# A change to a kernel

A Trainium2 kernel in Tile for eight cores. Each change is traced through the code before it is run; then its result is given, and at the end why.

## The inputs

From the reference program:

~~~python
D_MODEL = 1024
BATCH = 1
SEQ = 1024
DEPTH = 1
N_MEM = 256
ATTN_HEADS = 8
ATTN_KV_HEADS = 2
ATTN_HEAD_DIM = 64
ATTN_WIDTH = ATTN_HEADS * ATTN_HEAD_DIM
ATTN_KV_WIDTH = ATTN_KV_HEADS * ATTN_HEAD_DIM
WINDOW = 128
BLOCK = 128
RET_HEADS = 4
RET_HEAD_DIM = 128
RET_WIDTH = RET_HEADS * RET_HEAD_DIM
RET_CHUNK = 128
MIX_WIDTH = ATTN_WIDTH + RET_WIDTH
IN_COLS = ATTN_WIDTH + 2 * ATTN_KV_WIDTH + 4 * RET_WIDTH
XA_HEADS = 4
XA_HEAD_DIM = D_MODEL // XA_HEADS
D_FF = -(-(8 * D_MODEL) // (3 * 256)) * 256
ROPE_THETA = 10000.0
EPS = 1e-6
kernel_name = "hybrid_swa_retention_memxattn_block"
_drawn_inputs = setup_float32
def setup_float32(seed: int = 0) -> dict:
    key = jax.random.key(0)
    ks = jax.random.split(key, 24)
    f32 = jnp.float32
    def w(k, shape, fan_in):
        return jax.random.normal(k, shape, f32) * (fan_in ** -0.5)
    def gain(k, n):
        return 1.0 + 0.05 * jax.random.normal(k, (DEPTH, n), f32)
    base = 1.0 - jnp.exp2(-5.0 - jnp.arange(RET_HEADS, dtype=f32))
    base_logit = jnp.log(base / (1.0 - base))
    return {
        "x": jax.random.normal(ks[0], (BATCH, SEQ, D_MODEL), f32),
        "mem": jax.random.normal(ks[1], (BATCH, N_MEM, D_MODEL), f32),
        "norm_mix_pre": gain(ks[2], D_MODEL),
        "norm_mix_post": gain(ks[3], D_MODEL),
        "w_in": w(ks[4], (DEPTH, D_MODEL, IN_COLS), D_MODEL),
        "attn_sink": 0.5 * jax.random.normal(ks[5], (DEPTH, ATTN_HEADS), f32),
        "attn_out_norm": gain(ks[6], ATTN_WIDTH),
        "ret_decay_fwd": base_logit[None] + 0.1 * jax.random.normal(ks[7], (DEPTH, RET_HEADS), f32),
        "ret_decay_bwd": base_logit[None] + 0.1 * jax.random.normal(ks[8], (DEPTH, RET_HEADS), f32),
        "ret_gn": gain(ks[9], RET_WIDTH),
        "w_out": w(ks[10], (DEPTH, MIX_WIDTH, D_MODEL), MIX_WIDTH),
        "norm_xa_pre": gain(ks[11], D_MODEL),
        "norm_xa_post": gain(ks[12], D_MODEL),
        "norm_mem": gain(ks[13], D_MODEL),
        "xa_wq": w(ks[14], (DEPTH, D_MODEL, D_MODEL), D_MODEL),
        "xa_wkv": w(ks[15], (DEPTH, D_MODEL, 2 * D_MODEL), D_MODEL),
        "xa_wo": w(ks[16], (DEPTH, D_MODEL, D_MODEL), D_MODEL),
        "norm_ffn_pre": gain(ks[17], D_MODEL),
        "norm_ffn_post": gain(ks[18], D_MODEL),
        "ffn_w_gu": w(ks[19], (DEPTH, D_MODEL, 2 * D_FF), D_MODEL),
        "ffn_w_down": w(ks[20], (DEPTH, D_FF, D_MODEL), D_FF),
    }
def setup_float32(seed=0):
    import zlib
    import numpy as np
    out = dict(_drawn_inputs(seed))
    spreads = {}
    factors = {'attn_sink': 8.0, 'ret_gn': 2.868}
    for name, (base, spread) in spreads.items():
        noise = np.random.default_rng([zlib.crc32(name.encode()), seed]).standard_normal(out[name].shape)
        drawn = base * np.exp(spread * noise) if base else spread * noise
        out[name] = __import__('jax').numpy.asarray(drawn.astype(out[name].dtype))
    for name, factor in factors.items():
        out[name] = (out[name] * factor).astype(out[name].dtype)
    return out
def setup_inputs():
    return {k: jnp.asarray(v).astype(jnp.bfloat16) for k, v in setup_float32(0).items()}
~~~

## The kernel

This version passes the check below.

~~~python
import numpy as np
import ml_dtypes
import concourse.bass as bass
from concourse import mybir
from concourse.libnrt import (
    PhysicalAddress,
    get_dma_mask_from_physical,
    logical_to_physical_core_id,
)
BF = mybir.dt.bfloat16
F32 = mybir.dt.float32
ACT = mybir.ActivationFunctionType
OP = mybir.AluOpType
AX = mybir.AxisListType
POOL = mybir.EngineType.Pool
GROUP = [list(range(8))]
NEG = -30000.0
EPS = 1e-6
WINDOW = 3
def input_shard_spec():
    return {
        "x": (None, "core_a", None),
        "ffn_w_down": (None, "hbm", None),
    }
def half_table():
    out = np.zeros((2, 128, 2308), np.float32)
    q = np.arange(128)[:, None]
    j = np.arange(128)[None, :]
    none = np.full((128, 128), NEG)
    for half in range(2):
        pos = np.arange(half * 512, half * 512 + 512, dtype=np.float32)
        for n, d in enumerate((64, 128)):
            inv = (10000.0 ** (-np.arange(0, d, 2, dtype=np.float32) / d)).astype(np.float32)
            ang = inv[:, None] * pos[None, :]
            reps = 128 // (d // 2)
            out[half, :, n * 1024 : n * 1024 + 512] = np.tile(np.cos(ang), (reps, 1))
            out[half, :, n * 1024 + 512 : n * 1024 + 1024] = np.tile(np.sin(ang), (reps, 1))
        out[half, :, 2048:2176] = none if half == 0 else np.where(j >= q, 0.0, NEG)
        out[half, :, 2176:2304] = none if half == 1 else np.where(j <= q, 0.0, NEG)
        out[half, :, 2304:2308] = (1, 0, 1, 1) if half else (0, 1, 512, -1)
    return out
def const_table():
    q = np.arange(128)[:, None]
    j = np.arange(128)[None, :]
    rots = []
    for d in (64, 128):
        r = np.zeros((128, 128), np.float32)
        for i in range(128):
            if i % d < d // 2:
                r[i + d // 2, i] = -1.0
            else:
                r[i - d // 2, i] = 1.0
        rots.append(r)
    return np.concatenate(
        [
            np.eye(128),
            rots[0],
            rots[1],
            np.where(j >= q, 0.0, NEG),
            np.where(j <= q, 0.0, NEG),
        ],
        axis=1,
    ).astype(np.float32)
def core_of(arm, rank):
    base = arm.logical - arm.logical % 8
    phys = logical_to_physical_core_id((base + rank) % 128, int(arm) // 128, trn_type="TRN2")
    pa = PhysicalAddress.from_phys(phys)
    assert pa.rid == arm.pa.rid
    return pa, get_dma_mask_from_physical(arm.pa.phys % 128, phys)
def split_mask(mask, parts, k):
    engines = [e for e in range(16) if mask >> e & 1]
    n = len(engines) // parts
    return sum(1 << e for e in engines[k * n : (k + 1) * n])
def point_to_point(tc, cc, *plans):
    for arm in tc.SwitchCoreId([POOL], n=256):
        rank = arm.logical % 8
        for n, plan in enumerate(plans):
            transfers = []
            for peer, share, shares, pieces in plan(rank):
                pa, mask = core_of(arm, peer)
                transfers.append(
                    bass.RemoteDMATransfer(
                        dma_engine_mask=split_mask(mask, shares, share),
                        pieces=[
                            ([src], [bass.Dst(dst, rid=pa.rid, pnc=pa.pnc, write_sem=cc.sems[n].sem)])
                            for src, dst in pieces
                        ],
                    )
                )
            cc.remote_dma_fused(transfers)
def kernel(tc, ins, outs):
    nc = tc.nc
    out = outs[0]
    V, S, G, T, SP = nc.vector, nc.scalar, nc.gpsimd, nc.tensor, nc.sync
    d_half = nc.inline_tensor(half_table().astype(ml_dtypes.bfloat16), name="half_tab")
    d_cb = nc.inline_tensor(const_table().astype(ml_dtypes.bfloat16), name="const_b")
    NC = const_table().shape[1]
    pid = SP.partition_id()
    i4 = pid % 4
    half = pid // 4
    par = pid % 2
    with (
        tc.sbuf_pool(name="w", bufs=1) as W,
        tc.sbuf_pool(name="t", bufs=2) as WK,
        tc.sbuf_pool(name="p3", bufs=3) as PP,
        tc.psum_pool(name="pa", bufs=4) as PA,
        tc.psum_pool(name="pb", bufs=4) as PB,
        tc.manual_schedule(engines={mybir.EngineType.PE, mybir.EngineType.Activation, mybir.EngineType.DVE}),
    ):
        def wt(name, shape, dt=BF, tag=None):
            return W.tile(shape, dt, name=name, tag=tag or name)
        after = mybir.DependencyInfo(mybir.DependencyClass.Sync, mybir.DependencyReason.DATA)
        bulk = []
        def load(dst, src):
            inst = SP.dma_start(out=dst, in_=src)
            if len(bulk) >= WINDOW:
                tc.add_manual_dep(inst.ins, bulk[-WINDOW].ins.name, after, reason="bulk window")
            bulk.append(inst)
        vr = wt("vr", [8, 128])
        S.dma_start(out=vr[:], in_=ins["norm_mix_pre"][0, :].rearrange("(k p) -> k p", p=128))
        cb = wt("cb", [128, NC])
        x_sb = [wt(f"x{b}", [128, 1024], tag=f"e{b}") for b in range(4)]
        for b in range(4):
            SP.dma_start(out=x_sb[b][:], in_=ins["x"][0, b * 128 : (b + 1) * 128, :])
        dec = wt("dec", [128, 2])
        S.dma_start(out=cb[:], in_=d_cb[:, :])
        ident, rotA, rotR, mL, mR = (cb[:, n * 128 : (n + 1) * 128] for n in range(5))
        w_in = ins["w_in"][0].rearrange("(k p) c -> p k c", p=128)
        w1 = wt("w1", [128, 8, 832], tag="wo")
        htab = wt("htab", [128, 2308], tag="x2")
        def part(n, dst):
            SP.dma_start(out=w1[:, :, dst : dst + 128], in_=w_in[:, :, bass.ds(i4 * 128 + (768 + 512 * n), 128)])
        SP.dma_start(out=w1[:, :, 0:128], in_=w_in[:, :, bass.ds(i4 * 128, 128)])
        SP.dma_start(out=w1[:, :, 128:192], in_=w_in[:, :, bass.ds((i4 // 2) * 64 + 512, 64)])
        SP.dma_start(out=dec[:, 0:1], in_=ins["ret_decay_fwd"][0:1, bass.ds(i4, 1)].broadcast_to([128, 1]))
        SP.dma_start(out=dec[:, 1:2], in_=ins["ret_decay_bwd"][0:1, bass.ds(i4, 1)].broadcast_to([128, 1]))
        SP.dma_start(out=htab[:], in_=d_half[bass.ds(half, 1), :, :].rearrange("o p c -> p (o c)"))
        sink = wt("sink", [128, 2])
        SP.dma_start(out=sink[:], in_=ins["attn_sink"][0:1, bass.ds(i4 * 2, 2)].broadcast_to([128, 2]))
        SP.dma_start(out=w1[:, :, 640:704], in_=w_in[:, :, bass.ds((i4 // 2) * 64 + 640, 64)])
        part(2, 704)
        part(1, 384)
        part(0, 256)
        part(3, 512)
        vr2 = wt("vr2", [29, 128])
        for n, name in enumerate(("norm_xa_pre", "norm_mem", "norm_ffn_pre")):
            SP.dma_start(out=vr2[8 * n : 8 * n + 8, :], in_=ins[name][0, :].rearrange("(k p) -> k p", p=128))
        SP.dma_start(out=vr2[24:28, :], in_=ins["attn_out_norm"][0, :].rearrange("(k p) -> k p", p=128))
        SP.dma_start(out=vr2[28:29, :], in_=ins["ret_gn"][0:1, bass.ds(i4 * 128, 128)])
        mem_sb = [wt(f"mem{b}", [128, 1024], tag=f"e{8 + b}") for b in range(2)]
        for b in range(2):
            load(mem_sb[b][:], ins["mem"][0, b * 128 : (b + 1) * 128, :])
        wkv = wt("wkv", [128, 8, 256], tag="x1")
        w_kv = ins["xa_wkv"][0].rearrange("(k p) c -> p k c", p=128)
        load(wkv[:, :, 0:128], w_kv[:, :, bass.ds(pid * 128, 128)])
        load(wkv[:, :, 128:256], w_kv[:, :, bass.ds(pid * 128 + 1024, 128)])
        def big(name, src, k, cols, tag=None):
            t = wt("w_" + name, [128, k, cols], tag=tag)
            view = src.rearrange("(k p) c -> p k c", p=128)
            for a in range(k):
                load(t[:, a, :], view[:, a, :])
            return t
        w_out = big("out", ins["w_out"][0], 8, 1024, tag="wout")
        x_own = wt("x_own", [128, 1024])
        load(x_own[:], ins["x"][0, bass.ds(i4 * 128, 128), :])
        nwb = {}
        def rowvec(name):
            nwb[name] = wt("b_" + name, [128, 1024])
            load(nwb[name][:], ins[name][0:1, :].broadcast_to([128, 1024]))
        rowvec("norm_mix_post")
        wgu = wt("wgu", [128, 8, 2, 1408])
        gu = ins["ffn_w_gu"][0].rearrange("(k p) c -> p k c", p=128)
        def load_gu(lo, n):
            for part_ in range(2):
                for k in range(0, 8, 2):
                    load(
                        wgu[:, k : k + 2, part_, lo : lo + n],
                        gu[:, k : k + 2, bass.ds(par * 1408 + (2816 * part_ + lo), n)],
                    )
        wq_b = big("q1", ins["xa_wq"][0, 512:1024, :], 4, 1024, tag="wqb")
        load_gu(0, 384)
        S.preload_act_table_set("natural_log_exp_and_others")
        zero = wt("zero", [128, 512])
        V.memset(zero[:], 0.0)
        def warm(n):
            ps = PA.tile([128, 512], F32, name="warm", tag="a")
            for _ in range(n):
                T.matmul(ps[:], zero[:, 0:128], zero[:], start=True, stop=True)
        qz = wt("qz", [128, 2, 512])
        neg_half = wt("neg_half", [128, 4], F32)
        G.memset(neg_half[:], -0.5)
        epsc = wt("epsc", [128, 1], F32)
        G.memset(epsc[:], EPS)
        G.memset(qz[64:128, 0, :], 0.0)
        G.memset(qz[0:64, 1, :], 0.0)
        kL, kR = wt("kL", [128, 128]), wt("kR", [128, 128])
        vL, vR = wt("vL", [128, 64]), wt("vR", [128, 64])
        for t in (kL, kR, vL, vR):
            G.memset(t[:], 0.0)
        ext = wt("ext", [128, 128])
        dist = wt("dist", [128, 896], F32, tag="tmp")
        G.iota(dist[:], [[1, 896]], base=-384, channel_multiplier=-1, allow_small_or_imprecise_dtypes=True)
        posq = wt("posq", [128, 512], F32, tag="xp")
        G.iota(posq[:], [[1, 512]], base=0, channel_multiplier=0, allow_small_or_imprecise_dtypes=True)
        posk = wt("posk", [128, 4], F32)
        G.iota(posk[:], [[128, 4]], base=0, channel_multiplier=1, allow_small_or_imprecise_dtypes=True)
        warm(12)
        def row_square(src, part, name, on_act=True):
            junk = WK.tile([128, 1024], BF, name="junk")
            ssq = wt("q_" + name, [128, 1], F32)
            if on_act:
                S.activation(junk[:, part], src[:, part], ACT.Square, scale=1.0 / 32, accum_out=ssq[:])
            else:
                V.scalar_tensor_tensor(junk[:, part], src[:, part], 1.0 / 1024, src[:, part], OP.mult, OP.mult, accum_out=ssq[:])
            return ssq
        def pow_rstd(mean_sq, name):
            r2 = wt(name + "p", [128, 1], F32)
            G.tensor_tensor(r2[:], mean_sq[:], neg_half[:, 0:1], OP.pow)
            return r2
        def row_scale(src, r, name, tag):
            o = wt("n_" + name, [128, 1024], tag=tag)
            V.tensor_scalar(o[:], src[:], r[:], None, OP.mult)
            return o
        vps = PA.tile([128, 8], BF, name="vps", tag="a")
        T.transpose(vps[:], vr[0:8, :], ident[0:8, 0:8])
        vc1 = wt("vc1", [128, 8], F32)
        xT = wt("xT", [128, 8, 512], tag="wqa")
        row, half0, half1 = slice(0, 1024), slice(0, 512), slice(512, 1024)
        q_x0 = row_square(x_sb[0], row, "x0")
        S.activation(q_x0[:], q_x0[:], ACT.Ln, bias=epsc[:])
        S.activation(q_x0[:], q_x0[:], ACT.Exp, scale=-0.5)
        q_x1 = row_square(x_sb[1], row, "x1", False)
        V.tensor_scalar(q_x1[:], q_x1[:], EPS, None, OP.add)
        r_x1 = pow_rstd(q_x1, "x1")
        q_x2 = row_square(x_sb[2], row, "x2")
        G.tensor_scalar(q_x2[:], q_x2[:], EPS, None, OP.add)
        r_x2 = pow_rstd(q_x2, "x2")
        xn = [row_scale(x_sb[0], q_x0, "x0", "e4"), row_scale(x_sb[1], r_x1, "x1", "e5")]
        q_x3 = row_square(x_sb[3], half0, "x3")
        q_x3b = row_square(x_sb[3], half1, "x3b", False)
        V.tensor_copy(vc1[:], vps[:])
        V.scalar_tensor_tensor(q_x3[:], q_x3[:], EPS, q_x3b[:], OP.add, OP.add)
        r_x3 = pow_rstd(q_x3, "x3")
        nc_mix = vc1[:, 0:8]
        xn.append(row_scale(x_sb[2], r_x2, "x2", "e6"))
        def x_turn(b, pair):
            for k in range(8):
                T.transpose(pair[k // 4][:, k % 4, b % 2 * 128 : b % 2 * 128 + 128], xn[b][:, k * 128 : (k + 1) * 128], ident)
        def x_out(b2, pair, ks):
            for k in ks:
                dst = xT[:, k, b2 * 256 : b2 * 256 + 256]
                if k < 4:
                    V.tensor_scalar(dst, pair[0][:, k, :], nc_mix[:, k : k + 1], None, OP.mult)
                else:
                    S.activation(dst, pair[1][:, k - 4, :], ACT.Copy, scale=nc_mix[:, k : k + 1])
        xps = [[PA.tile([128, 4, 256], BF, name="xps", tag="a") for _ in range(2)] for _ in range(1)]
        x_turn(0, xps[0])
        x_turn(1, xps[0])
        x_out(0, xps[0], (0, 4, 5, 6, 7))
        xps.append([PA.tile([128, 4, 256], BF, name="xps", tag="a") for _ in range(2)])
        xn.append(row_scale(x_sb[3], r_x3, "x3", "e7"))
        x_out(0, xps[0], (1, 2, 3))
        x_turn(2, xps[1])
        x_turn(3, xps[1])
        x_out(1, xps[1], range(8))
        V.tensor_copy(w1[:, :, 192:256], w1[:, :, 128:192])
        ab = wt("ab", [128, 2], F32)
        V.tensor_scalar(ab[:], dec[:], -1.0, None, OP.mult)
        V.tensor_tensor(ab[:], ab[:], dec[:], OP.min)
        S.activation(ab[:], ab[:], ACT.Exp)
        S.activation(ab[:], ab[:], ACT.Ln, bias=1.0)
        lg = wt("lg", [128, 2], F32)
        V.tensor_scalar(lg[:], dec[:], 0.0, None, OP.min)
        hf = wt("hf", [128, 4], F32)
        V.tensor_copy(hf[:], htab[:, 2304:2308])
        V.tensor_tensor(lg[:], lg[:], ab[:], OP.subtract)
        lgf, lgb = lg[:, 0:1], lg[:, 1:2]
        far = wt("far", [128, 4], F32)
        own = wt("own", [128, 4], F32)
        for t, first, second in ((own, hf[:, 1:2], hf[:, 0:1]), (far, hf[:, 0:1], hf[:, 1:2])):
            V.tensor_tensor(t[:, 0:1], lgf, first, OP.mult)
            V.scalar_tensor_tensor(t[:, 0:1], lgb, second, t[:, 0:1], OP.mult, OP.add)
            V.tensor_scalar(t[:, 1:3], hf[:, 2:4], t[:, 0:1], None, OP.mult)
        V.tensor_tensor(own[:, 3:4], own[:, 1:2], own[:, 0:1], OP.subtract)
        nlb = wt("nlb", [128, 1], F32)
        V.tensor_scalar(nlb[:], lgb, -1.0, None, OP.mult)
        everything = slice(0, 128)
        def proj(c0, parts=1):
            ps = PA.tile([128, 512], F32, name="z", tag="a")
            w = 512 // parts
            for p_ in range(parts):
                for k in (4, 0, 5, 1, 6, 7, 2, 3):
                    T.matmul(ps[:, p_ * w : p_ * w + w], w1[:, k, c0 : c0 + 128], xT[:, k, p_ * w : p_ * w + w], start=(k == 4), stop=(k == 3))
            return ps
        def rope_copy(ps, scale, tab, eng):
            z = WK.tile([128, 512], BF, name="zsb")
            S.activation(z[:], ps[:], ACT.Copy, scale=scale)
            t1 = WK.tile([128, 512], BF, name="rt1")
            eng.tensor_tensor(t1[:], z[:], htab[:, tab : tab + 512], OP.mult)
            return z, t1
        def rope_rot(z, rot):
            rp = PA.tile([128, 512], F32, name="zr", tag="a")
            T.matmul(rp[:], rot, z[:], start=True, stop=True)
            return rp
        def rope_add(t1, rp, tab, outs_):
            t2 = WK.tile([128, 512], BF, name="rt2")
            V.tensor_tensor(t2[:], rp[:], htab[:, tab + 512 : tab + 1024], OP.mult)
            for rows, o in outs_:
                V.tensor_tensor(o, t1[rows, :], t2[rows, :], OP.add)
        rv = wt("rv", [128, 4, 128])
        v_own = wt("v_own", [128, 4, 64])
        def v_pair(b2):
            vp = PA.tile([128, 2, 192], F32, name="vp", tag="a")
            for bb in range(2):
                b = b2 * 2 + bb
                for k in range(8):
                    T.matmul(vp[:, bb, :], xT[:, k, b * 128 : (b + 1) * 128], w1[:, k, 640:832], start=(k == 0), stop=(k == 7))
            return vp
        def v_copy(b2, vp):
            S.activation(v_own[:, b2 * 2 : b2 * 2 + 2, :], vp[:, :, 0:64], ACT.Copy)
            S.activation(rv[:, b2 * 2 : b2 * 2 + 2, :], vp[:, :, 64:192], ACT.Copy)
        def transposed_start(sizes, pool, tag):
            begun, k = [], 0
            for n in sizes:
                ps = pool.tile([128, n, 128], F32, name="hps", tag=tag)
                T.matmul(ps[:].rearrange("p a b -> p (a b)"), zero[:, 0:128], zero[:, 0 : n * 128], start=True, stop=False)
                begun.append((list(range(k, k + n)), ps))
                k += n
            return begun
        def transposed_add(x_b, begun):
            for ks, ps in begun:
                for k in ks:
                    T.matmul(ps[:, k - ks[0], :], x_b[:, k * 128 : (k + 1) * 128], ident, start=False, stop=False)
        arow = wt("arow", [128, 4, 128])
        def keys(blk):
            return kL[:] if blk < 0 else kR[:] if blk > 3 else kT[:, blk * 128 : (blk + 1) * 128]
        def values(blk):
            return vL[:] if blk < 0 else vR[:] if blk > 3 else v_own[:, blk, :]
        def scores(b, top=True):
            rowL = htab[:, 2048:2176] if b == 0 else mL
            rowR = hRs if b == 3 else mRs
            nm = PP.tile([128, 2], F32, name="nm")
            srs = []
            for h in range(2):
                sr = PB.tile([128, 512], F32, name="sr", tag="b")
                q = qz[:, h, b * 128 : (b + 1) * 128]
                T.matmul(sr[:, 0:128], q, keys(b - 1), start=True, stop=False)
                T.matmul(sr[:, 0:128], ident, rowL, start=False, stop=True)
                T.matmul(sr[:, 128:256], q, keys(b), start=True, stop=True)
                T.matmul(sr[:, 256:385], ident, rowR[:, h, :], start=True, stop=False)
                T.matmul(sr[:, 256:384], q, keys(b + 1), start=False, stop=True)
                if top:
                    minus_max(sr, nm, h)
                srs.append(sr)
            p = PP.tile([128, 2, 385], BF, name="p")
            den = PP.tile([128, 2], F32, name="den")
            return srs, nm, p, den
        def minus_max(sr, nm, h):
            V.tensor_reduce(nm[:, h : h + 1], sr[:, 0:385], AX.X, OP.max, negate=True)
        def exps(srs, nm, p, den, heads=(0, 1)):
            for h in heads:
                S.activation(p[:, h, :], srs[h][:, 0:385], ACT.Exp, bias=nm[:, h : h + 1], accum_out=den[:, h : h + 1])
            return p, den
        def turn(p, den, on_act):
            return turn_end(turn_start(p), den, on_act)
        def turn_start(p, pool=PA, tag="a"):
            pp = pool.tile([128, 6, 128], BF, name="pp", tag=tag)
            for h in range(2):
                for kb_ in range(3):
                    T.transpose(pp[:, h * 3 + kb_, :], p[:, h, kb_ * 128 : (kb_ + 1) * 128], ident)
            return pp
        def turn_end(pp, den, on_act):
            pT = WK.tile([128, 6, 128], BF, name="pT")
            V.reciprocal(den[:], den[:])
            if on_act:
                S.activation(pT[:], pp[:], ACT.Copy)
            else:
                V.tensor_copy(pT[:], pp[:])
            return pT
        def weigh(b, pT, den):
            op = PA.tile([128, 2, 64], F32, name="op", tag="a")
            weigh_start(b, pT, op[:])
            weigh_end(b, op[:], den)
        def weigh_start(b, pT, op):
            for h in range(2):
                for kb_ in range(3):
                    T.matmul(op[:, h, :], pT[:, h * 3 + kb_, :], values(b + kb_ - 1), start=(kb_ == 0), stop=(kb_ == 2))
        def weigh_end(b, op, den):
            V.tensor_tensor(
                arow[:, b, :].rearrange("p (h d) -> p h d", h=2), op, den[:].unsqueeze(2).broadcast_to([128, 2, 64]), OP.mult
            )
        mRs, hRs = wt("mRs", [128, 2, 129]), wt("hRs", [128, 2, 129])
        for t, m in ((mRs, mR), (hRs, htab[:, 2176:2304])):
            V.tensor_copy(t[:, :, 0:128], m.unsqueeze(1).broadcast_to([128, 2, 128]))
            V.tensor_copy(t[:, :, 128], sink[:])
        kT = wt("kT", [128, 512])
        qT_z = proj(0, 2)
        kT_z = proj(128)
        zq, t1q = rope_copy(qT_z, 0.125, 0, V)
        rpq = rope_rot(zq, rotA)
        vp0 = v_pair(0)
        rope_add(t1q, rpq, 0, [(slice(0, 64), qz[0:64, 0, :]), (slice(64, 128), qz[64:128, 1, :])])
        zk, t1k = rope_copy(kT_z, 1.0, 0, V)
        rpk = rope_rot(zk, rotA)
        v_copy(0, vp0)
        vp1 = v_pair(1)
        rope_add(t1k, rpk, 0, [(everything, kT[:])])
        v_copy(1, vp1)
        with tc.collective(replica_groups=GROUP, shared_outs=[kL[:], kR[:], vL[:], vR[:]], sems=1, stream="halo") as cc:
            def plan(rank):
                if rank < 4:
                    return [(rank + 4, 0, 1, [(kT[:, 384:512], kL[:]), (v_own[:, 3, :], vL[:])])]
                return [(rank - 4, 0, 1, [(kT[:, 0:128], kR[:]), (v_own[:, 0, :], vR[:])])]
            point_to_point(tc, cc, plan)
            cc.wait_inc(cc.sems[0], 8, acquire=[kL[:], kR[:], vL[:], vR[:]], expected_ns=6000)
        kd = wt("kd", [128, 4], F32)
        S.activation(kd[:], posk[:], ACT.Exp, bias=own[:, 3:4], scale=own[:, 2:3])
        tq = wt("tq", [128, 512])
        S.activation(tq[:], posq[:], ACT.Exp, bias=far[:, 1:2], scale=far[:, 2:3])
        dm = wt("dm", [128, 896], F32, tag="kva")
        V.tensor_scalar(dm[:], dist[:], nlb[:], None, OP.mult)
        V.scalar_tensor_tensor(dm[:], dist[:], lgf, dm[:], OP.mult, OP.min)
        rk_z = proj(384)
        vps2 = PA.tile([128, 29], BF, name="vps2", tag="a")
        T.transpose(vps2[:], vr2[:], ident[0:29, 0:29])
        vc = wt("vc", [128, 29], F32)
        V.tensor_copy(vc[:], vps2[:])
        nc_xa, nc_mem, nc_ffn = (vc[:, 8 * n : 8 * n + 8] for n in range(3))
        nc_attn = vc[:, 24:28]
        gn_c = vc[:, 28:29]
        dmask = wt("dmask", [128, 896])
        S.activation(dmask[:], dm[:], ACT.Exp)
        s1 = scores(1)
        zrk, t1rk = rope_copy(rk_z, 128.0 ** -0.5, 1024, G)
        rprk = rope_rot(zrk, rotR)
        rkT = wt("rkT", [128, 512])
        qm = wt("qm", [128, 2], F32)
        def mem_square(b):
            junk = WK.tile([128, 1024], BF, name="junk")
            S.activation(junk[:], mem_sb[b][:], ACT.Square, scale=1.0 / 32, accum_out=qm[:, b : b + 1])
        def act_rstd(dst, mean_sq):
            S.activation(dst, mean_sq, ACT.Ln, bias=epsc[:])
            S.activation(dst, dst, ACT.Exp, scale=-0.5)
        mem_square(0)
        rm = wt("rm", [128, 2], F32)
        p1, den1 = exps(*s1)
        rq_z = proj(256)
        rope_add(t1rk, rprk, 1024, [(everything, rkT[:])])
        rkp = PA.tile([128, 4, 128], BF, name="rkp", tag="a")
        for n in range(4):
            T.transpose(rkp[:, n, :], rkT[:, n * 128 : (n + 1) * 128], ident)
        zrq, t1rq = rope_copy(rq_z, 1.0, 1024, G)
        s2 = scores(2)
        dgm = wt("dgm", [128, 2, 128])
        kx = wt("kx", [128, 4, 128], tag="e5")
        for n in range(4):
            S.activation(kx[:, n, :], rkp[:, n, :], ACT.Copy, scale=kd[:, n : n + 1])
        pT1 = turn(p1, den1, False)
        rprq = rope_rot(zrq, rotR)
        p2, den2 = exps(*s2)
        rqT = wt("rqT", [128, 512])
        rope_add(t1rq, rprq, 1024, [(everything, rqT[:])])
        g_z = PA.tile([128, 512], F32, name="g_z", tag="a")
        def proj_g(ks):
            for k in ks:
                T.matmul(g_z[:], w1[:, k, 512:640], xT[:, k, :], start=(k == 0), stop=(k == 7))
        stp = PA.tile([128, 128], F32, name="stp", tag="a")
        for n in range(4):
            T.matmul(stp[:], kx[:, n, :], rv[:, n, :], start=(n == 0), stop=(n == 3))
        state = wt("state", [128, 128])
        S.activation(state[:], stp[:], ACT.Copy)
        mem_square(1)
        with tc.collective(replica_groups=GROUP, shared_outs=[ext[:]], sems=1, stream="state") as cc:
            point_to_point(tc, cc, lambda rank: [(rank ^ 4, 0, 1, [(state[:], ext[:])])])
            cc.wait_inc(cc.sems[0], 8, acquire=[ext[:]], expected_ns=6000)
        qx = wt("qx", [128, 512], tag="e4")
        G.tensor_tensor(qx[:], rqT[:], tq[:], OP.mult)
        sd = [wt(f"sd{m}", [128, 512], tag=f"e{m}") for m in range(4)]
        def decay_scores(m):
            pool, tag = ((PA, "a"), (PB, "b"))[m % 2]
            sp = pool.tile([128, 512], F32, name="sp", tag=tag)
            T.matmul(sp[:], rkT[:, m * 128 : (m + 1) * 128], rqT[:], start=True, stop=True)
            return sp
        def decayed(m, sp):
            V.tensor_tensor(sd[m][:], sp[:], dmask[:, 384 - 128 * m : 896 - 128 * m], OP.mult)
        proj_g(range(0, 2))
        weigh(1, pT1, den1)
        s0 = scores(0, False)
        minus_max(s0[0][0], s0[1], 0)
        sp0 = decay_scores(0)
        decayed(0, sp0)
        sp1 = decay_scores(1)
        p0, den0 = exps(*s0, heads=(0,))
        proj_g(range(2, 4))
        pT2 = turn(p2, den2, True)
        minus_max(s0[0][1], s0[1], 1)
        sp2 = decay_scores(2)
        decayed(1, sp1)
        exps(*s0, heads=(1,))
        act_rstd(rm[:], qm[:])
        sp3 = decay_scores(3)
        proj_g(range(4, 8))
        decayed(2, sp2)
        decayed(3, sp3)
        gt = wt("gt", [128, 512], F32)
        S.activation(gt[:], g_z[:], ACT.Exp, scale=-1.0)
        s3 = scores(3)
        S.activation(gt[:], gt[:], ACT.Ln, bias=1.0)
        for b in range(2):
            G.tensor_scalar(dgm[:, b, :], ident, rm[:, b : b + 1], None, OP.mult)
        pT0 = turn(p0, den0, False)
        yps = []
        for n2 in range(2):
            yps.append(PA.tile([128, 2, 128], F32, name="yp", tag="a"))
            for n in (2 * n2, 2 * n2 + 1):
                c = slice(n * 128, (n + 1) * 128)
                for m in range(4):
                    T.matmul(yps[n2][:, n % 2, :], sd[m][:, c], rv[:, m, :], start=(m == 0), stop=False)
                T.matmul(yps[n2][:, n % 2, :], qx[:, c], ext[:], start=False, stop=True)
        ops2 = PA.tile([128, 2, 2, 64], F32, name="op2", tag="a")
        weigh_start(2, pT2, ops2[:, 0])
        weigh_start(0, pT0, ops2[:, 1])
        x1_begin = transposed_start([4, 4], PB, "b")
        yp = lambda n: yps[n // 2][:, n % 2, :]
        S.activation(gt[:], gt[:], ACT.Exp, scale=-1.0)
        p3, den3 = exps(*s3)
        st6 = wt("st6", [128, 4, 6], F32)
        mv = wt("mv", [128, 4, 2], F32)
        for n in range(4):
            V.bn_stats(st6[:, n, :], yp(n))
        for n in range(4):
            V.bn_aggr(mv[:, n, :], st6[:, n, :])
        rs = wt("rs", [128, 4], F32)
        act_rstd(rs[:], mv[:, :, 1])
        sg = wt("sg", [128, 512], tag="e7")
        V.tensor_tensor(sg[:], gt[:], g_z[:], OP.mult)
        weigh_end(2, ops2[:, 0], den2)
        pp3 = turn_start(p3, PB, "b")
        pT3 = WK.tile([128, 6, 128], BF, name="pT")
        S.activation(pT3[:, 0:3, :], pp3[:, 0:3, :], ACT.Copy)
        nmr = wt("nmr", [128, 2], F32)
        V.scalar_tensor_tensor(nmr[:], mv[:, 2:4, 0], -1.0, rs[:, 2:4], OP.mult, OP.mult)
        yn = wt("yn", [128, 4, 128])
        for n in range(2):
            V.tensor_scalar(yn[:, n, :], yp(n), mv[:, n, 0:1], rs[:, n : n + 1], OP.subtract, OP.mult)
        for n in range(2, 4):
            S.activation(yn[:, n, :], yp(n), ACT.Identity, bias=nmr[:, n - 2 : n - 1], scale=rs[:, n : n + 1])
        transposed_add(x_own, x1_begin)
        memT = wt("memT", [128, 8, 256])
        def mem_turn(j):
            pool, tag = ((PB, "b"), (PA, "a"))[j % 2]
            ps = pool.tile([128, 2, 256], F32, name="mps", tag=tag)
            for k in range(2):
                for b in range(2):
                    c = (2 * j + k) * 128
                    T.matmul(ps[:, k, b * 128 : b * 128 + 128], mem_sb[b][:, c : c + 128], dgm[:, b, :], start=True, stop=True)
            return ps
        def mem_turn_out(j, ps):
            if j < 2:
                for k in range(2):
                    S.activation(memT[:, 2 * j + k, :], ps[:, k, :], ACT.Copy, scale=nc_mem[:, 2 * j + k : 2 * j + k + 1])
            else:
                V.tensor_tensor(
                    memT[:, 2 * j : 2 * j + 2, :], ps[:], nc_mem[:, 2 * j : 2 * j + 2].unsqueeze(2).broadcast_to([128, 2, 256]), OP.mult
                )
        mps = [mem_turn(0)]
        weigh_end(0, ops2[:, 1], den0)
        V.reciprocal(den3[:], den3[:])
        rT = wt("rT", [128, 4, 128], tag="e6")
        for n2 in range(2):
            ynp = PA.tile([128, 2, 128], BF, name="ynp", tag="a")
            for n in range(2):
                T.transpose(ynp[:, n, :], yn[:, 2 * n2 + n, :], ident)
            V.scalar_tensor_tensor(
                rT[:, 2 * n2 : 2 * n2 + 2, :], ynp[:], gn_c,
                sg[:, 256 * n2 : 256 * n2 + 256].rearrange("p (n c) -> p n c", n=2), OP.mult, OP.mult,
            )
        S.activation(pT3[:, 3:6, :], pp3[:, 3:6, :], ACT.Copy)
        weigh(3, pT3, den3)
        mps.append(mem_turn(1))
        for j in range(2):
            mem_turn_out(j, mps[j])
        for j in range(2, 4):
            mem_turn_out(j, mem_turn(j))
        arcv = wt("arcv", [128, 4, 128])
        rrcv = wt("rrcv", [128, 4, 128])
        with tc.collective(replica_groups=GROUP, shared_outs=[arcv[:], rrcv[:]], sems=2, stream="mix") as cc:
            def plan(src, dst):
                def to(rank):
                    base = rank - rank % 4
                    return [(base + (rank + s) % 4, s, 4, [(src[:, (rank + s) % 4, :], dst[:, rank % 4, :])]) for s in range(4)]
                return to
            point_to_point(tc, cc, plan(rT, rrcv), plan(arow, arcv))
            cc.wait_inc(cc.sems[0], 16, acquire=[rrcv[:]], expected_ns=5000)
            cc.wait_inc(cc.sems[1], 16, acquire=[arcv[:]], expected_ns=5000)
        kvs = wt("kvs", [128, 512])
        def mem_keys(ps, ks):
            for k in ks:
                T.matmul(ps[:], wkv[:, k, 0:128], memT[:, k, :], start=(k == 0), stop=(k == 7))
        def mem_values():
            ps = PA.tile([128, 2, 128], F32, name="mv_ps", tag="a")
            for b in range(2):
                for k in range(8):
                    T.matmul(ps[:, b, :], memT[:, k, b * 128 : (b + 1) * 128], wkv[:, k, 128:256], start=(k == 0), stop=(k == 7))
            return ps
        def kv_gather(n, ps):
            mine = kvs[:, 256 * n : 256 * n + 256]
            S.activation(mine, ps, ACT.Copy)
            with tc.collective(replica_groups=GROUP, shared_outs=[kva[:, n]], sems=1, stream=f"kv{n}") as cc:
                inc = cc.remote_dma_broadcast_einops(kva[:, n], mine, remote_sem=cc.sems[0], repeat="R p f -> S p R f")
                cc.wait_inc(cc.sems[0], inc, acquire=[kva[:, n]], expected_ns=8000)
        kva = wt("kva", [128, 2, 8, 256])
        sa = wt("sa", [128, 1], F32)
        arow_in = arcv[:].rearrange("p r c -> p (r c)")
        junk = WK.tile([128, 1024], BF, name="junk")
        sb = wt("sb", [128, 1], F32)
        S.activation(junk[:, 0:256], arow_in[:, 0:256], ACT.Square, scale=512.0 ** -0.5, accum_out=sa[:])
        V.scalar_tensor_tensor(
            junk[:, 256:512], arow_in[:, 256:512], 1.0 / 512, arow_in[:, 256:512], OP.mult, OP.mult, accum_out=sb[:]
        )
        V.tensor_scalar(sb[:], sb[:], EPS, None, OP.add)
        S.activation(sa[:], sa[:], ACT.Ln, bias=sb[:])
        S.activation(sa[:], sa[:], ACT.Exp, scale=-0.5)
        dga = wt("dga", [128, 128], tag="dg")
        V.tensor_scalar(dga[:], ident, sa[:], None, OP.mult)
        H = (slice(0, 512), slice(512, 1024))
        def rows_part(ps, n, lhs, w, ks, start, stop):
            for idx, k in enumerate(ks):
                T.matmul(ps[:], lhs(k), w(k)[:, H[n]], start=start and idx == 0, stop=stop and idx == len(ks) - 1)
        Q = tuple(slice(n * 256, (n + 1) * 256) for n in range(4))
        def bank_pair(name):
            return [PB.tile([128, 512], F32, name=name, tag="b") for _ in range(2)]
        def bank_quad(name):
            return [PB.tile([128, 256], F32, name=name, tag="b") for _ in range(4)]
        def quarter_part(ps, n, lhs, w, ks, start, stop):
            for idx, k in enumerate(ks):
                T.matmul(ps[n][:], lhs(k), w(k)[:, Q[n]], start=start and idx == 0, stop=stop and idx == len(ks) - 1)
        w_out_k = lambda k: w_out[:, k, :]
        k_ps = PA.tile([128, 256], F32, name="k_ps", tag="a")
        mem_keys(k_ps, range(6))
        mix = [pool.tile([128, 256], F32, name="mix", tag=tag) for pool, tag in ((PA, "a"), (PA, "a"), (PB, "b"), (PB, "b"))]
        for n in range(4):
            quarter_part(mix, n, lambda k: rrcv[:, k - 4, :], w_out_k, range(4, 8), True, False)
        mem_keys(k_ps, (6, 7))
        aps = PA.tile([128, 4, 128], F32, name="aps", tag="a")
        for k in range(4):
            T.matmul(aps[:, k, :], arow_in[:, k * 128 : (k + 1) * 128], dga[:], start=True, stop=True)
        aT = wt("aT", [128, 4, 128])
        for k in (0, 2):
            V.tensor_tensor(aT[:, k : k + 2, :], aps[:, k : k + 2, :], nc_attn[:, k : k + 2].unsqueeze(2).broadcast_to([128, 2, 128]), OP.mult)
        kv_gather(0, k_ps[:])
        for n in range(4):
            quarter_part(mix, n, lambda k: aT[:, k, :], w_out_k, range(4), False, True)
        mv_ps = mem_values()
        wq_h = [big("q0", ins["xa_wq"][0, 0:512, :], 4, 1024, tag="wqa"), wq_b]
        wq = lambda k: wq_h[k // 4][:, k % 4, :]
        wo = big("o", ins["xa_wo"][0], 8, 1024, tag="wo")
        rowvec("norm_xa_post")
        rowvec("norm_ffn_post")
        load_gu(384, 512)
        load_gu(896, 512)
        wd = []
        for k in range(11):
            t = wt(f"wd{k}", [128, 1024], tag=f"e{k}")
            load(t[:], ins["ffn_w_down"][0, k * 128 : (k + 1) * 128, :])
            wd.append(t)
        def quarter_stats(f, w_name, t, name):
            jk = WK.tile([128, 1024], BF, name="junk")
            ssq = wt("q_" + name, [128, 4], F32)
            s0 = wt("s_" + name, [128, 1], F32)
            for n in range(4):
                S.activation(jk[:, Q[n]], f[n][:], ACT.Square, scale=1.0 / 32, accum_out=ssq[:, n : n + 1])
                if n == 3:
                    V.tensor_tensor(s0[:], s0[:], ssq[:, 2:3], OP.add)
                V.tensor_tensor(t[:, Q[n]], f[n][:], nwb[w_name][:, Q[n]], OP.mult)
                if n == 1:
                    V.scalar_tensor_tensor(s0[:], ssq[:, 0:1], EPS, ssq[:, 1:2], OP.add, OP.add)
            return rstd_of(ssq[:, 3:4], s0, name)
        def rstd_of(rest, s0, name):
            r_ = wt("r_" + name, [128, 1], F32)
            S.activation(r_[:], rest, ACT.Ln, bias=s0[:])
            S.activation(r_[:], r_[:], ACT.Exp, scale=-0.5)
            return r_
        def row_sums(src, name, order=(0, 1)):
            jk = WK.tile([128, 1024], BF, name="junk")
            ssq = wt("q_" + name, [128, 2], F32)
            for i, n in enumerate(order):
                S.activation(jk[:, H[n]], src[:, H[n]], ACT.Square, scale=1.0 / 32, accum_out=ssq[:, i : i + 1])
                yield ssq
        def row_rstd2(ssq, name):
            s0 = wt("s_" + name, [128, 1], F32)
            V.tensor_scalar(s0[:], ssq[:, 0:1], EPS, None, OP.add)
            return rstd_of(ssq[:, 1:2], s0, name)
        def residual(f, x_old, begun, w_name, cols, dst, name, split=False):
            t = wt("t_" + name, [128, 1024], tag="tmp")
            r = quarter_stats(f, w_name, t, name)
            dg = wt("dg_" + name, [128, 128], tag="dg")
            V.tensor_scalar(dg[:], ident, r[:], None, OP.mult)
            o = wt(name, [128, 1024], F32)
            if split:
                S.activation(o[:, H[1]], t[:, H[1]], ACT.Copy, scale=r[:])
                G.tensor_tensor(o[:, H[1]], o[:, H[1]], x_old[:, H[1]], OP.add)
            for ks, ps in begun:
                for k in ks:
                    T.matmul(ps[:, k - ks[0], :], t[:, k * 128 : (k + 1) * 128], dg[:], start=False, stop=k == ks[-1])
            for j, (ks, ps) in enumerate(begun):
                if j % 2 == 0:
                    for k in ks:
                        S.activation(dst(k, k + 1), ps[:, k - ks[0] : k - ks[0] + 1, :], ACT.Copy, scale=cols[:, k : k + 1])
                else:
                    n = len(ks)
                    V.tensor_tensor(
                        dst(ks[0], ks[0] + n), ps[:], cols[:, ks[0] : ks[0] + n].unsqueeze(2).broadcast_to([128, n, 128]), OP.mult
                    )
            def rows():
                for n in range(1 if split else 2):
                    V.scalar_tensor_tensor(o[:, H[n]], t[:, H[n]], r[:], x_old[:, H[n]], OP.mult, OP.add)
                return o
            return rows
        h1T = wt("h1T", [128, 8, 128], tag="m1")
        x1_rows = residual(mix, x_own, x1_begin, "norm_mix_post", nc_xa, lambda a, b: h1T[:, a:b, :], "x1", True)
        x1 = x1_rows()
        kv_gather(1, mv_ps[:].rearrange("p b c -> p (b c)"))
        x1b = wt("x1b", [128, 1024], tag="m3")
        for n in range(2):
            G.tensor_copy(x1b[:, H[n]], x1[:, H[n]])
        h1_sums = row_sums(x1, "h1", (1, 0))
        next(h1_sums)
        q2T = wt("q2T", [128, 8, 128], tag="m2")
        r16 = wt("r16", [128, 1], F32)
        xm = wt("xm", [128, 4], F32)
        xp = wt("xp", [128, 4, 256])
        xd = wt("xd", [128, 4], F32)
        xpn = wt("xpn", [128, 4, 256])
        xpT = wt("xpT", [128, 8, 128], tag="m1b")
        xoT = wt("xoT", [128, 8, 128], tag="m2b")
        xs = {}
        qps = {}
        def query(h):
            qps[h] = PA.tile([128, 2, 128], F32, name="qps", tag="a")
            for d in range(2):
                c = 2 * h + d
                for k in range(8):
                    T.matmul(qps[h][:, d, :], wq(k)[:, c * 128 : (c + 1) * 128], h1T[:, k, :], start=(k == 0), stop=(k == 7))
        def query_pair(h):
            for n in (h, h + 1):
                qps[n] = PA.tile([128, 2, 128], F32, name="qps", tag="a")
            ks = (0, 1, 4, 5, 6, 7, 2, 3)
            steps = [(n, 0, k) for k in ks for n in (h, h + 1)] + [(n, 1, k) for n in (h, h + 1) for k in ks]
            for n, d, k in steps:
                c = 2 * n + d
                T.matmul(qps[n][:, d, :], wq(k)[:, c * 128 : (c + 1) * 128], h1T[:, k, :], start=(k == 0), stop=(k == 3))
        def query_out(h):
            S.activation(q2T[:, 2 * h : 2 * h + 2, :], qps[h][:], ACT.Copy)
        def mem_scores(h):
            xs[h] = PB.tile([128, 256], F32, name="xs", tag="b")
            for d in range(2):
                T.matmul(xs[h][:], q2T[:, 2 * h + d, :], kva[:, 0, 2 * h + d, :], start=(d == 0), stop=(d == 1))
        def mem_top(h):
            c = xm[:, h : h + 1]
            V.tensor_reduce(c, xs[h][:], AX.X, OP.max, negate=True)
            V.tensor_tensor(c, c, r16[:], OP.mult)
        def mem_exp(h):
            S.activation(xp[:, h, :], xs[h][:], ACT.Exp, bias=xm[:, h : h + 1], scale=r16[:], accum_out=xd[:, h : h + 1])
        def mem_norm(h):
            V.reciprocal(xd[:, h : h + 1], xd[:, h : h + 1])
            V.tensor_scalar(xpn[:, h, 0:128], ident, xd[:, h : h + 1], None, OP.mult)
        xpp = {}
        def mem_flip(h):
            xpp[h] = PA.tile([128, 2, 128], F32, name="xpp", tag="a")
            for m in range(2):
                T.matmul(xpp[h][:, m, :], xp[:, h, m * 128 : (m + 1) * 128], xpn[:, h, 0:128], start=True, stop=True)
        def mem_flip_out(h):
            V.tensor_copy(xpT[:, 2 * h : 2 * h + 2, :], xpp[h][:])
        xo = {}
        def mem_weigh(h):
            xo[h] = PA.tile([128, 2, 128], F32, name="xo", tag="a")
            for d in range(2):
                for m in range(2):
                    T.matmul(
                        xo[h][:, d, :], kva[:, 1, 2 * h + d, 128 * m : 128 * m + 128], xpT[:, 2 * h + m, :],
                        start=(m == 0), stop=(m == 1),
                    )
        def mem_weigh_out(h):
            S.activation(xoT[:, 2 * h : 2 * h + 2, :], xo[h][:], ACT.Copy)
        def wo_part(h, ns=range(4)):
            for n in ns:
                quarter_part(ops, n, lambda k: xoT[:, k, :], lambda k: wo[:, k, :], (2 * h, 2 * h + 1), h == 0, h == 3)
        query_pair(0)
        s_h1 = wt("s_h1", [128, 1], F32)
        q_h1 = next(h1_sums)
        query_out(0)
        V.tensor_scalar(s_h1[:], q_h1[:, 0:1], EPS, 256.0, OP.add, OP.mult)
        S.activation(r16[:], q_h1[:, 1:2], ACT.Ln, bias=s_h1[:], scale=256.0)
        S.activation(r16[:], r16[:], ACT.Exp, scale=-0.5)
        query_out(1)
        mem_scores(0)
        mem_top(0)
        query(2)
        mem_exp(0)
        query_out(2)
        mem_scores(1)
        mem_top(1)
        mem_norm(0)
        query(3)
        mem_exp(1)
        query_out(3)
        mem_scores(2)
        mem_flip(0)
        mem_top(2)
        mem_scores(3)
        mem_exp(2)
        mem_flip_out(0)
        mem_norm(1)
        mem_top(3)
        mem_weigh(0)
        mem_weigh_out(0)
        mem_exp(3)
        mem_flip(1)
        mem_flip_out(1)
        ops = bank_quad("ops")
        wo_part(0, (0, 1))
        mem_weigh(1)
        mem_weigh_out(1)
        mem_norm(2)
        mem_flip(2)
        mem_flip_out(2)
        mem_norm(3)
        wo_part(0, (2, 3))
        wo_part(1, (0, 1))
        mem_weigh(2)
        mem_weigh_out(2)
        mem_flip(3)
        mem_flip_out(3)
        wo_part(1, (2, 3))
        wo_part(2, (0, 1))
        mem_weigh(3)
        mem_weigh_out(3)
        wo_part(2, (2, 3))
        wo_part(3)
        h2T = wt("h2T", [128, 2, 8, 128], tag="memT")
        warm(3)
        x2_begin = transposed_start([2] * 4, PA, "a")
        transposed_add(x1b, x2_begin)
        x2_rows = residual(ops, x1, x2_begin, "norm_xa_post", nc_ffn, lambda a, b: h2T[:, 0, a:b, :], "x2")
        with tc.collective(replica_groups=GROUP, shared_outs=[h2T[:, 1, :, :]], sems=1, stream="ffn_in") as cc:
            point_to_point(tc, cc, lambda rank: [(rank ^ 1, 0, 1, [(h2T[:, 0, :, :], h2T[:, 1, :, :])])])
            cc.wait_inc(cc.sems[0], 16, acquire=[h2T[:, 1, :, :]], expected_ns=4000)
        x2 = x2_rows()
        r2 = row_rstd2(list(row_sums(x2, "h2"))[0], "h2")
        dg = wt("dg", [128, 128], F32, tag="an")
        V.tensor_scalar(dg[:], ident, r2[:], None, OP.mult)
        rB = wt("rB", [128, 2, 128], F32, tag="tq")
        ones = wt("ones", [128, 128], F32, tag="arow")
        G.memset(ones[:], 1.0)
        actT = wt("actT", [128, 11, 2, 128], tag="kva")
        gat = [wt(f"gat{n}", [128, 2, 8, 256], tag=("wout", "wqa")[n]) for n in range(2)]
        def gate_up(gp, t, part_, slots):
            for k in range(8):
                T.matmul(
                    gp[:, part_, slots, :], wgu[:, k, part_, t * 128 : (t + 1) * 128], h2T[:, slots, k, :], start=(k == 0), stop=(k == 7)
                )
        def spread():
            rps = PB.tile([128, 128], F32, name="rps", tag="b")
            T.matmul(rps[:], ones[:], dg[:], start=True, stop=True)
            V.tensor_copy(rB[:, 0, :], rps[:])
            with tc.collective(replica_groups=GROUP, shared_outs=[rB[:, 1, :]], sems=1, stream="ffn_r") as cc:
                point_to_point(tc, cc, lambda rank: [(rank ^ 1, 0, 1, [(rB[:, 0, :], rB[:, 1, :])])])
                cc.wait_inc(cc.sems[0], 16, acquire=[rB[:, 1, :]], expected_ns=4000)
        S.preload_act_table_set("silu_and_others")
        first = [PA.tile([128, 2, 2, 128], F32, name="gp", tag="a") for _ in range(2)]
        for slot in range(2):
            for t in range(2):
                for part_ in range(2):
                    gate_up(first[t], t, part_, slice(slot, slot + 1))
                if slot == 1 and t == 0:
                    spread()
        for t in range(11):
            if t < 2:
                gp = first[t]
            else:
                gp = PA.tile([128, 2, 2, 128], F32, name="gp", tag="a")
                for part_ in range(2):
                    gate_up(gp, t, part_, slice(0, 2))
            sl = WK.tile([128, 2, 128], BF, name="sl")
            gr = WK.tile([128, 2, 128], F32, name="gr", tag="zsb")
            V.tensor_tensor(gr[:], gp[:, 0, :, :], rB[:], OP.mult)
            S.activation(sl[:], gr[:], ACT.Silu)
            ur = WK.tile([128, 2, 128], BF, name="ur", tag="rt1")
            V.tensor_tensor(ur[:], gp[:, 1, :, :], rB[:], OP.mult)
            V.tensor_tensor(actT[:, t, :, :], sl[:], ur[:], OP.mult)
            if 2 <= t < 10:
                V.memset(gat[(t - 2) // 4][:, (t - 2) % 4 // 2, (t - 2) % 2 * 4 : (t - 2) % 2 * 4 + 4, :], 0.0)
        f1 = bank_pair("f1")
        fs = wt("fs", [128, 1024], tag="m3")
        for n in range(2):
            rows_part(f1[n], n, lambda k: actT[:, k, 1, :], lambda k: wd[k], range(11), True, True)
            if n == 0:
                V.tensor_copy(fs[:, H[n]], f1[n][:])
            else:
                S.activation(fs[:, H[n]], f1[n][:], ACT.Copy)
        fr = wt("fr", [128, 1024], tag="xpn")
        with tc.collective(replica_groups=GROUP, shared_outs=[fr[:]], sems=1, stream="ffn_out") as cc:
            point_to_point(tc, cc, lambda rank: [(rank ^ 1, 0, 1, [(fs[:], fr[:])])])
            cc.wait_inc(cc.sems[0], 16, acquire=[fr[:]], expected_ns=4000)
        S.preload_act_table_set("natural_log_exp_and_others")
        f0 = bank_quad("f0")
        ty = wt("ty", [128, 1024], F32, tag="tmp")
        for ns in ((0, 1), (2,), (3,)):
            for n in ns:
                quarter_part(f0, n, lambda k: actT[:, k, 0, :], lambda k: wd[k], range(11), True, False)
            for n in ns:
                T.matmul(f0[n][:], ident, fr[:, Q[n]], start=False, stop=True)
        ry = quarter_stats(f0, "norm_ffn_post", ty, "y")
        y = wt("y", [128, 1024], tag="xp")
        piece = [gat[n // 2][:, n % 2] for n in range(4)]
        with tc.collective(replica_groups=GROUP, shared_outs=piece, sems=4, stream="out") as cc:
            for n in range(4):
                V.scalar_tensor_tensor(y[:, Q[n]], ty[:, Q[n]], ry[:], x2[:, Q[n]], OP.mult, OP.add)
                if n % 2:
                    (SP, S)[n // 2].dma_start(out=out[0, 0:128, H[n // 2]], in_=y[:, H[n // 2]])
            for arm in tc.SwitchCoreId([POOL], n=256):
                rank = arm.logical % 8
                pa, mask = core_of(arm, 0)
                for n in range(4):
                    cc.remote_dma_fused([
                        bass.RemoteDMATransfer(
                            dma_engine_mask=mask, srcs=[y[:, Q[n]]],
                            dsts=[bass.Dst(piece[n][:, rank, :], rid=pa.rid, pnc=pa.pnc, write_sem=cc.sems[n].sem)],
                        )
                    ])
                if rank == 0:
                    for n in range(4):
                        cc.wait_inc(cc.sems[n], 4 * 16 + 4 * 8, acquire=[piece[n]])
        for n in range(4):
            (SP, S)[n % 2].dma_start(
                out=out[0, 128:1024, n * 256 : (n + 1) * 256].rearrange("(r p) c -> p r c", p=128),
                in_=gat[n // 2][:, n % 2, 1:8],
            )
~~~

## The check

Each version is built for the chip and then run in the instruction-level simulator with its race detector on. The run must end, and the outputs must be finite and agree with the reference within bounds. A version can fail by a data race, a semaphore race, a deadlock, NaN or inf, wrong values, a read of memory that it has not written, or a refusal by the build. The simulator fills memory that was never written with NaN and refuses most reads of bytes that still belong to an earlier tile. Tile gives a tile its slot at its first write; tiles of one tag take their slots in the order in which the code first writes them, while other ready work may be reordered; a deadlock over slots is found when the kernel is built. The race detector takes semaphore waits and drains, with what follows from them, as order. Queue order serves between TensorE's matmuls and transposes, except in the row-tile case below; on another engine it does not order a compute instruction's write after an earlier compute instruction's read, whatever the distance. It also counts as data races, when nothing orders them, two engines on one PSUM bank and 32-partition quadrant, reads included; two matmuls from different row tiles of one tiling mode into one bank and quadrant; and two Pool instructions in which different Q7 cores both read or both write the same 16 partitions, the cores being counted from each operand's start partition. A wait on an engine's compute instruction covers its earlier compute instructions. Most reads of SBUF or PSUM bytes last written under another tensor's name are refused, padding included.

## Change 1, to the kernel above

~~~diff
--- before.py
+++ after.py
@@ -606,9 +606,12 @@
         def kv_gather(n, ps):
             mine = kvs[:, 256 * n : 256 * n + 256]
             S.activation(mine, ps, ACT.Copy)
-            with tc.collective(replica_groups=GROUP, shared_outs=[kva[:, n]], sems=1, stream=f"kv{n}") as cc:
-                inc = cc.remote_dma_broadcast_einops(kva[:, n], mine, remote_sem=cc.sems[0], repeat="R p f -> S p R f")
-                cc.wait_inc(cc.sems[0], inc, acquire=[kva[:, n]], expected_ns=8000)
+            with tc.collective(replica_groups=GROUP, shared_outs=[kva[:, n]], sems=2, stream=f"kv{n}") as cc:
+                def half(x):
+                    return lambda rank: [(rank ^ x ^ s, s, 4, [(mine, kva[:, n, rank, :])]) for s in range(4)]
+                point_to_point(tc, cc, half(0), half(4))
+                cc.wait_inc(cc.sems[0], 16, acquire=[kva[:, n]], expected_ns=4000)
+                cc.wait_inc(cc.sems[1], 8, acquire=[kva[:, n]], expected_ns=4000)
         kva = wt("kva", [128, 2, 8, 256])
         sa = wt("sa", [128, 1], F32)
         arow_in = arcv[:].rearrange("p r c -> p (r c)")
@@ -764,12 +767,12 @@
             S.activation(xp[:, h, :], xs[h][:], ACT.Exp, bias=xm[:, h : h + 1], scale=r16[:], accum_out=xd[:, h : h + 1])
         def mem_norm(h):
             V.reciprocal(xd[:, h : h + 1], xd[:, h : h + 1])
-            V.tensor_scalar(xpn[:, h, 0:128], ident, xd[:, h : h + 1], None, OP.mult)
+            V.tensor_scalar(xpn[:, h, :], xp[:, h, :], xd[:, h : h + 1], None, OP.mult)
         xpp = {}
         def mem_flip(h):
-            xpp[h] = PA.tile([128, 2, 128], F32, name="xpp", tag="a")
+            xpp[h] = PA.tile([128, 2, 128], BF, name="xpp", tag="a")
             for m in range(2):
-                T.matmul(xpp[h][:, m, :], xp[:, h, m * 128 : (m + 1) * 128], xpn[:, h, 0:128], start=True, stop=True)
+                T.transpose(xpp[h][:, m, :], xpn[:, h, m * 128 : (m + 1) * 128], ident)
         def mem_flip_out(h):
             V.tensor_copy(xpT[:, 2 * h : 2 * h + 2, :], xpp[h][:])
         xo = {}
~~~

### Trace

1. The diff, hunk by hunk.
 - `kv_gather`: the collective goes from `sems=1` to `sems=2`. `remote_dma_broadcast_einops` gives way to `point_to_point` with plans `half(0)` and `half(4)`. Each sends `mine` (128 x 256 bf16) to `kva[:, n, rank, :]` on four peers. Two waits replace one: 16 on `cc.sems[0]` and 8 on `cc.sems[1]`, both acquiring `kva[:, n]`.
 - `mem_norm`: the second DVE instruction now writes all of `xpn[:, h, :]` from `xp[:, h, :]`, where it wrote a scaled identity into columns 0:128.
 - `mem_flip`: `xpp[h]` (pool PA, tag "a") becomes BF, and two `T.transpose` of `xpn` replace two matmuls of `xp` by the diagonal.

2. Peers. `rank ^ x ^ s` with s = 0..3 runs by hand as follows. Rank 0 with x=0 gives 0,1,2,3, and with x=4 gives 4,5,6,7. Rank 5 with x=0 gives 5,4,7,6, and with x=4 gives 1,0,3,2. Rank 7 with x=4 gives 3,2,1,0. Every core reaches all eight cores once, itself included. XOR is symmetric, so every core also receives from all eight once. Sending to itself is already done in the mix plan at s=0.

3. Which slot is written? The destination `kva[:, n, rank, :]` uses the sender's rank, which `point_to_point` passes as `plan(rank)`. The removed pattern `"R p f -> S p R f"` also put source R into slot R. Senders therefore write eight disjoint 512-byte pieces per partition, covering all of `kva[:, n]`. Shapes agree: `mine` is [128, 256] and the slot is [128, 256].

4. Do the names bind correctly? `half` is also `pid // 4` in the kernel. The inner `def half(x)` is local to `kv_gather`, whose body does not use the outer value, and the `htab` load keeps the outer one. The lambda takes `n` from `kv_gather`, not the `n` of `enumerate(plans)` in another function. `x` is bound per call. `kva` is created before `kv_gather(0, k_ps[:])` runs. Binding is sound.

5. Do the counts match? Mask sizes follow from the existing waits. In mix, four same-half senders with `shares`=4 fill 16, so 4 engines each and a mask of 16. Halo and state, across halves with one share, wait for 8. The output wait `4 * 16 + 4 * 8` gives 16 for each of ranks 0-3 and 8 for each of ranks 4-7. In `half(0)`, `split_mask` gives 16 // 4 = 4 engines, and four senders make 16. In `half(4)` it gives 8 // 4 = 2 engines, and four senders make 8. Both waits equal the full sums. Halo carries two pieces in one transfer and still waits for 8, so the count is per engine, and one piece here changes nothing. All pairs across halves are not printed; 4-7 to 0 and every rank to its `^4` partner are, and they agree on 8.

6. Can a wait be met by the wrong increments? Plan 0 increments only `cc.sems[0]` and plan 1 only `cc.sems[1]`, through `write_sem=cc.sems[n].sem`. Each wait takes the full total, so no partial mixture of senders meets it. The Trainium skill's DMA page warns that an intermediate value says nothing about which bytes have landed; no intermediate value is used.

7. Is acquiring `kva[:, n]` twice harmful? After the first wait, slots from the other half may still be arriving. No reader is printed between the two waits: `kva[:, 0]` is read first in `mem_scores(0)` and `kva[:, 1]` in `mem_weigh(0)`. Both come after both waits in the code. The second acquire names the whole region again, so a reader of any slot is tied to it, and it overlaps the first acquire, which orders the two. How the builder records an acquire is not printed. On the printed lines every arriving byte is covered before a read.

8. Is `mine` complete and stable? `S.activation(mine, ps, ACT.Copy)` writes it before the sends. `kv_gather(1)` writes kvs columns 256:512, disjoint from 0:256, and tag "kvs" has no other tile. The readiness of peers' `kva`, whose slot held `dm`, remains with `tc.collective` and `shared_outs`, as in the other collectives.

9. Could the Pool waits form a cycle? Each core issues both sends before either wait, and neither send depends on an arriving kv piece. All cores enter kv0 before kv1. No cycle appears.

10. `mem_norm`. The new operand `xp[:, h, :]` is written by `mem_exp(h)`, which also writes `xd`, already read by the reciprocal. Order holds for each head: exp(0) precedes norm(0), exp(1) precedes norm(1), and exp(2) and exp(3) precede norm(2) and norm(3). Input and output are bf16 SBUF, [128, 256], both at partition 0; the scalar `xd` is F32 [128, 1]. `xpn` was already declared [128, 4, 256], so there is no growth. The reciprocal-to-scalar hazard on DVE exists in the old line too and needs a semaphore, since the DRAIN does not order it; Tile emits it from the tile access.

11. `mem_flip`. Is the algebra the same? Before: out[m, q] = xp[q, m] times 1/xd[q]. Now: the transpose of xpn[q, m] = xp[q, m] / xd[q], giving the same [m, q]. Only the bf16 rounding differs. `T.transpose` writes the input dtype, and `xpn`, `ident` and `xpp` are all BF. The skill's PSUM page warns that a transpose of 2-byte elements writes pairs; here each output run is 128 elements, starting at byte 0 or 256, even and aligned, so every element lands.

12. PSUM effects. The transpose clears the bank's bits and never accumulates. The two halves of `xpp` do not accumulate either, and the first half's data survives the second's clear. The tile still takes one PA bank at the same point in tag order, so slot order is unchanged. `mem_flip_out` copies all 256 written columns, after the transposes. Later tiles in that slot begin with `start=True` matmuls.

13. WAR and reuse. The flip no longer reads `xp`, so `y`, the next tile of tag "xp", waits for the DVE read instead. `fr` takes "xpn" after the transposes. It is fully overwritten by the peer's [128, 1024] before being read.

14. Weighing. No fault was found. The riskiest new access is the arrival of cross-half pieces in `kva[:, n, 4-7]` (or 0-3), closed by `cc.wait_inc(cc.sems[1], 8, acquire=[kva[:, n]], ...)`. What remains uncertain is the builder's treatment of a twice-acquired region and the unprinted cross-half masks. The forecast is a pass.

Verdict before the run: it passes the check (chance of passing: 85 in 100).

### Result

The version passed the check.

## Why change 1 passed

A near version deadlocked:

~~~text
concourse.bass_interp.DeadlockException: Deadlock detected!
 Core 5 deadlocked waiting for Sem111 (DVE_88), sem=103 is_ge 187 in instruction I-3983
 Core 5 deadlocked waiting for Sem116 (PE_88), sem=380 is_ge 382 in instruction I-2573
 C
~~~

From that version to this one:

~~~diff
--- before.py
+++ after.py
@@ -607,9 +607,10 @@
             mine = kvs[:, 256 * n : 256 * n + 256]
             S.activation(mine, ps, ACT.Copy)
-            with tc.collective(replica_groups=GROUP, shared_outs=[kva[:, n]], sems=1, stream=f"kv{n}") as cc:
-                point_to_point(
-                    tc, cc, lambda rank: [(rank ^ s, s, 8, [(mine, kva[:, n, rank, :])]) for s in range(8)]
-                )
+            with tc.collective(replica_groups=GROUP, shared_outs=[kva[:, n]], sems=2, stream=f"kv{n}") as cc:
+                def half(x):
+                    return lambda rank: [(rank ^ x ^ s, s, 4, [(mine, kva[:, n, rank, :])]) for s in range(4)]
+                point_to_point(tc, cc, half(0), half(4))
                 cc.wait_inc(cc.sems[0], 16, acquire=[kva[:, n]], expected_ns=4000)
+                cc.wait_inc(cc.sems[1], 8, acquire=[kva[:, n]], expected_ns=4000)
         kva = wt("kva", [128, 2, 8, 256])
         sa = wt("sa", [128, 1], F32)
~~~

The easiest place to break is the count behind `acquire=[kva[:, n]]`. `split_mask` gives each transfer `len(engines) // parts` engines, and each engine adds one to the receiver's semaphore. The passing waits fix the masks: mix (same half, 4 shares, 4 senders) gains 16, so 16 engines; halo and state (across halves, 1 share) gain 8, so 8 engines.

In this version `half(0)` sends with 16 // 4 = 4 engines from four senders, 16 on `cc.sems[0]`. `half(4)` sends with 8 // 4 = 2 engines from four senders, 8 on `cc.sems[1]`. Both declared counts are reached exactly, and every reader of `kva` needs both.

The near version cut every mask into 8 shares on one semaphore: 4 * (16 // 8) + 4 * (8 // 8) = 12, against `wait_inc(cc.sems[0], 16, ...)`. The count never reaches 16, so no reader of `kva` can start. The message shows Core 5 short on a DVE and a PE progress semaphore (103 of 187, 380 of 382). It does not name the kv semaphore, but a count of the code's instructions places the stop. Before `mem_scores(0)` the code issues 380 TensorE instructions, and before `mem_top(0)` it issues 103 on DVE. The two TensorE instructions that are missing from 382 are the matmuls of `mem_scores(0)`, the first readers of `kva[:, 0]`. The deciding rule comes from the code: the engines of each share, summed over the senders, must reach the announced count.

In `mem_norm` and `mem_flip`, the transpose keeps the softmax weights in one bf16 dtype, with even aligned runs.

On a chip. No chip run of this version is shown, and a pass in the simulator leaves that open.

The trace in hindsight. The forecast was right. Step 5 decided it: 4 engines by four senders is 16, 2 engines by four senders is 8; both recount correctly. The pass settles its doubt about unprinted cross-half masks, since the counts were met, and step 7's about acquiring one region twice. Step 7's "it overlaps the first acquire, which orders the two" was a guess: `cc.wait_inc` by default executes nothing itself and makes later accesses wait for each count. Step 9's "Pool waits" is false of `cc.wait_inc`: without `block_collective=True` it executes no Pool wait itself. Step 12's last sentence is too broad: the later `xpp` tiles of tag "a" begin with transposes, not `start=True` matmuls; these overwrite as well, so nothing depends on it.

To carry over. When a remote transfer is split into more shares or across halves, compute engines per share from each peer's mask with floor division, sum over senders for each semaphore, and compare with the announced count.
